# A change to a kernel

A Trainium2 kernel in raw Bass. Each change is traced through the code before it is run; then its result is given, and at the end why.

## The inputs

From the reference program:

~~~python
D_MODEL = 2048
BATCH = 1
SEQ = 256
DEPTH = 1
HEAD_DIM = 64
ATTN_HEADS = D_MODEL // 128
KV_HEADS = ATTN_HEADS // 4
Q_DIM = ATTN_HEADS * HEAD_DIM
KV_DIM = KV_HEADS * HEAD_DIM
WINDOW = 128
ATTN_BLOCK = 128
ROPE_THETA = 10000.0
D_INNER = D_MODEL
SSM_HEAD_DIM = 64
SSM_HEADS = D_INNER // SSM_HEAD_DIM
SSM_GROUPS = 4
D_STATE = 128
CONV_WIDTH = 4
CHUNK = 128
CONV_DIM = D_INNER + 2 * SSM_GROUPS * D_STATE
FFN_HIDDEN = -(-(8 * D_MODEL) // (3 * 256)) * 256
PLE_DIM = 256
IN_DIM = Q_DIM + 2 * KV_DIM + D_INNER + CONV_DIM + SSM_HEADS + 2 * D_MODEL
NORM_EPS = 1e-6
SSM_NORM_EPS = 1e-5
ATTN_WIDTH = D_MODEL // 2
N_Q_HEADS = ATTN_WIDTH // HEAD_DIM
N_KV_HEADS = N_Q_HEADS // 4
GQA_GROUP = N_Q_HEADS // N_KV_HEADS
N_BRANCH = 3
CMP_LEN = 32
CMP_STRIDE = 16
CMP_OVERLAP = CMP_LEN // CMP_STRIDE
SLC_LEN = 64
SLC_TOPK = 16
WINDOW_2 = 512
Q_BLOCK = 64
CONV_CHANNELS = D_MODEL - ATTN_WIDTH
CONV_TAPS = 31
D_MIX = ATTN_WIDTH + CONV_CHANNELS
FFN_CONV_TAPS = 3
def setup_inputs(seed=0):
    out = dict(first_inputs(seed))
    for name, value in second_inputs(seed + 1).items():
        if name != "x":
            out[name + "_2"] = value
    return out
def setup_inputs(seed=0):
    import zlib
    import numpy as np
    out = dict(_drawn_inputs(seed))
    spreads = {}
    factors = {'conv_b': 3.386,
     'd_skip': 3.203,
     'sinks': 7.612,
     'g_ple': 6.527,
     'mix_norm_g_2': 5.321,
     'cmp_pos_2': 2.846,
     'conv_b_2': 20.484,
     'conv_ln_g_2': 18.064,
     'conv_ln_b_2': 37.871,
     'ffn_norm_g_2': 3.89,
     'ffn_conv_b_2': 22.066,
     'final_norm_g_2': 22.075}
    for name, (base, spread) in spreads.items():
        noise = np.random.default_rng([zlib.crc32(name.encode()), seed]).standard_normal(out[name].shape)
        drawn = base * np.exp(spread * noise) if base else spread * noise
        out[name] = __import__('jax').numpy.asarray(drawn.astype(out[name].dtype))
    for name, factor in factors.items():
        out[name] = (out[name] * factor).astype(out[name].dtype)
    return out
~~~

## The kernel

This version passes the check below. Parts that the changes do not touch are left out, as marked.

~~~python
from collections import deque
import numpy as np
import concourse.bass as bass
from concourse import mybir
F32 = mybir.dt.float32
F32R = mybir.dt.float32r
I32 = mybir.dt.int32
ALU = mybir.AluOpType
ACT = mybir.ActivationFunctionType
AXX = mybir.AxisListType.X
ADD, SUB, MUL, MAX, MIN = ALU.add, ALU.subtract, ALU.mult, ALU.max, ALU.min
P = 128
T = 256
# ... lines 14 to 23 left out
LATE = 3
# ... lines 25 to 32 left out
SSD_END = max(SSD.values())
# ... lines 34 to 57 left out
        self.sem = nc.alloc_semaphore(name)
        self.n = len(names) or 1
        self.place = {s: j + 1 for j, s in enumerate(names)}
    def at(self, i, s=None):
        return i * self.n + (self.place[s] if s is not None else self.n)
# ... lines 63 to 66 left out
        self.plan, self.todo, self.live, self.width = plan, deque(), [], 1
# ... lines 68 to 78 left out
        for stage in list(self.live):
# ... lines 80 to 94 left out
def stage(name, i, n, late=0, gaps=()):
    out = [None] * late
    for ph in range(n):
        out.append(ph)
        if ph in gaps:
            out.append(None)
    return (name, i, out)
class Unit:
    def __init__(self, w, row0, nk, c0, rhs, ev, i, nc=256, more=0, nat=False, gens=(), gens2=(), before=(), mid=(),
                 banks=(0, 1, 2), pace=1, hold=0, k0=0, mode="one", quick=False):
        self.w, self.row0, self.nk, self.c0, self.rhs, self.ev, self.i = w, row0, nk, c0, rhs, ev, i
        self.nc, self.nat, self.gens, self.gens2 = nc, nat, list(gens), list(gens2)
# ... lines 107 to 109 left out
        self.before, self.mid, self.banks, self.pace, self.hold, self.k0 = before, mid, banks, pace, hold, k0
# ... lines 111 to 114 left out
def all_units():
    us = []
    add = lambda *p, **k: us.append(Unit(*p, **k))
    order = lambda i: "turn" if i else "joint"
    wide = (0, 1, 2, 3)
    for i in range(4):
        add("w_in", 0, 16, 256 * i, "U1", "ev_q", i, mode=order(i), mid=(("norm", 0, 0),) if i == 0 else (), hold=QHOLD if i == 0 else 0,
            banks=(3, 4) if i == 1 else (0, 1, 2),
            gens=([stage("rotary", 0, 3)] if i == 0 else []) + [stage("rope_q", i, 2)])
    add("w_in", 0, 16, 1024, "U1", "ev_k", 0, mode="turn", gens2=[stage("full_u1", 0, 4)], gens=[stage("rope_k", 0, 2), stage("rope_k", 1, 2)])
    add("w_in", 0, 16, 1280, "U1", "ev_v", 0, nc=288, more=6656, nat=True, mode="nat",
        gens=[2] + [attn1_stage(t, LATE if t == 1 else 0) for t in range(8)] + [1, stage("cums", 0, 2)])
    for i in range(12):
        add("w_in", 0, 16, 3584 + 256 * i, "U1", "ev_xbc", i, mode="full" if i < FULL_XBC else "turn",
            gens2=([2] if i == 0 else []) + [stage("conv4", i, 5)] + ([stage("dt", 0, 2)] if i == 0 else [1] if i == 11 else []))
    for i in range(8):
        add("w_in", 0, 16, 6688 + 256 * i, "U1", "ev_ga", i, mode="turn", before=("side",) if i == 0 else (),
            gens=[stage("ssd", g, SSD_END + 1) for g in range(4)] if i == 0 else ())
        add("w_attn_br", 0, 8, 256 * i, "AT", "ev_oa", i, mode="turn")
    for i in range(8):
        add("w_in", 0, 16, 1536 + 256 * i, "U1", "ev_z", i, mode="turn", banks=wide if i >= ZSIDE else (0, 1, 2),
            before=("side",) if i == ZSIDE else ())
    for i in range(8):
        add("w_in", 0, 16, 8736 + 256 * i, "U1", "ev_gs", i, mode="turn", banks=wide, mid=(("norm", 1, 0),) if i == 0 else (),
            hold=HOLD if i == 0 else 0)
    for i in range(8):
        add("w_ssd_br", 0, 16, 256 * i, "YH", "ev_os", i, mode=order(i), banks=wide)
    for i in range(8):
        add("w_o", 0, 16, 256 * i, "MH", "ev_h", i, mode=order(i), banks=wide)
    for half in range(2):
        for i in range(11):
            first = half == 0 and i == 0
            add("w_gate", 0, 16, 256 * (11 * half + i), "F1", "ev_g1", 11 * half + i, banks=wide, mode=order(11 * half + i),
                mid=(("norm", 2, 0),) if first else (), hold=HOLD if first else 0)
            add("w_up", 0, 16, 256 * (11 * half + i), "F1", "ev_u1", 11 * half + i, banks=wide, mode="turn")
        for i in range(8):
            if half and i == 3:
                us[-2].mid = (("load_p", 0, 0),)
                for j in range(8):
                    add("w_ple_proj", 0, 2, 256 * j, "PH", "ev_pp", j, banks=wide)
            add("w_down", 2816 * half, 22, 256 * i, "G1", "ev_h", 8 + 8 * half + i, banks=wide, k0=22 * half,
                mode=order(i))
    for i in range(8):
        add("w_ple_gate", 0, 16, 256 * i, "P1H", "ev_pg", i, mode=order(i), mid=(("norm", 3, 0),) if i == 0 else (),
# ... lines 159 to 161 left out
    for what in MIXER:
        name, i = what[0], int(what[1]) if what[1:2].isdigit() else 0
        opts = what[1:]
        k = dict(banks=(2, 0, 1) if three else (0, 1), before=())
# ... lines 166 to 173 left out
        if first:
            mid, k["hold"] = (("load_pos", 0, 0), ("join", 0, 0)), HOLD
# ... lines 176 to 179 left out
        if first is False and second:
            fu = [stage("full_u2", 0, 4)]
        else:
            fu = []
        second, first = first, False
        if name == "a":
            add("w_in_2", 0, 16, 2608 + 256 * i, "U2", "ev_ca", i, gens=fu, **k)
# ... lines 187 to 193 stand in the diff
            if i == 0:
                add("w_in_2", 0, 16, 1792, "U2", "ev_v2", 0, nat=True, **{**k, "mode": "one"})
            else:
                add("w_in_2", 0, 16, 1792 + 512, "U2", "ev_v2", 1, nc=304, nat=True, **{**k, "mode": "nat"})
        elif name == "q":
# ... lines 199 to 201 left out
            add("w_in_2", 0, 16, 256 * i, "U2", "ev_q2", i,                 gens=[attn2_stage(2 * i, 0), attn2_stage(2 * i + 1, 2 if i == 0 else 0)], **k)
        elif name == "x":
            for i in range(8):
                add("w_out_2", 1024, 8, 256 * i, "MXC", "ev_add", i, banks=(0, 1), before=k["before"] if i == 0 else (), quick=k["quick"])
        elif name == "y":
            for i in range(8):
                add("w_out_2", 0, 8, 256 * i, "MXA", "ev_h", 24 + i, mode="turn", banks=wide, before=k["before"] if i == 0 else (), quick=k["quick"])
    for half in range(2):
        for i in range(11):
            first = half == 0 and i == 0
            add("w_up_2", 0, 16, FFN + 256 * (11 * half + i), "F2", "ev_g2", 11 * half + i, banks=wide, mode=order(11 * half + i),
                mid=(("norm", 5, 0),) if first else (), hold=HOLD if first else 0)
            add("w_up_2", 0, 16, 256 * (11 * half + i), "F2", "ev_u2", 11 * half + i, banks=wide, mode="turn")
        for i in range(8):
            add("w_down_2", 2816 * half, 22, 256 * i, "G2", "ev_h" if not half else "ev_fin",
                32 + i if not half else i, banks=wide, k0=22 * half, mode=order(i))
    return us
def pieces(us):
    subs, gb, joins = [], 0, 0
    for n, u in enumerate(us):
# ... lines 222 to 227 left out
        if u.mode not in ("one", "full"):
# ... lines 229 to 233 left out
            u.join = None
            if u.mode != "nat" and u.ev not in ("ev_h", "ev_fin"):
                u.join = joins
# ... lines 237 to 240 left out
    a = next(s for s, x in enumerate(subs) if us[x[0]].rhs == "U2")
# ... lines 242 to 244 left out
    at, size = [], {}
# ... lines 246 to 275 left out
        for kind, t, ph in reversed(plan):
# ... lines 277 to 333 left out
def hybrid_block_kernel(nc, a, out):
# ... lines 335 to 339 left out
    def place(name, shape, dt=F32, at=None):
        n = 4
        for s in shape[1:]:
            n *= s
        if at is None:
            at = top[0]
            top[0] += (n + 31) // 32 * 32
        return nc.alloc_sbuf_tensor_at(name, shape, dt, offset=at)
# ... lines 348 to 350 left out
    at_ah = top[0]
# ... lines 352 to 373 left out
    W2 = nc.alloc_sbuf_tensor_at("W2C", [64, 2, 64], F32, offset=at_nat + 1408)
# ... lines 375 to 379 left out
    XS = place("XS", [P, 16, T], at=at_ch)
# ... lines 381 to 386 left out
    BCT = place("BCT", [P, 8, T], at=sc)
# ... lines 388 to 404 left out
    bg = at_big + 32768
    VN2 = place("VN2", [P, 2, 2, T], at=bg)
    VC = place("VC", [15, T], at=bg + 4096)
    KDC = place("KDC", [P, 4, 15], at=bg + 5120)
# ... lines 409 to 420 stand in the diff
    PPT = place("PPT", [P, 2, T], at=at_ch)
    PHL = place("PHL", [P, 2, 512], F32R, at=at_ch + 2048)
    PR = place("PR", [P, 16, T], at=at_ch + 8192)
    PS = nc.alloc_psum_tensor("PS", [P, 8, 512], F32)
    by_dist = nc.dram_tensor("bias_by_distance", [512, 16], F32).ap()
    by_head = nc.dram_tensor("bias_by_head", [16, 512], F32).ap()
    by_query = nc.dram_tensor("bias_by_query", [P, 16, 512], F32).ap()
# ... lines 428 to 435 left out
    def two(ap):
        return ap.unsqueeze(1).broadcast_to([ap.shape[0], 2, ap.shape[1]])
    def four(ap):
        return ap.unsqueeze(1).broadcast_to([ap.shape[0], 4, ap.shape[1]])
    def tail(ap, n):
        return ap.unsqueeze(ap.ndim).broadcast_to(list(ap.shape) + [n])
    def bank(b):
        return PS[:, b, :].rearrange("p (m t) -> p m t", m=2)
    def tiles(u, c0):
        lo, hi = u.pair
        if hi == lo + 1:
            return [(slice(0, 2), PS[:, lo:hi + 1, c0:c0 + T])]
        return [(slice(m, m + 1), PS[:, u.pair[m]:u.pair[m] + 1, c0:c0 + T]) for m in range(2)]
# ... lines 449 to 472 left out
    sinks, dtb, alog = ROW[:, 0:16], ROW[:, 16:48], ROW[:, 48:80]
    NSK = SM[:, 0:16]
    DT, AN, NCS, DSE = NAT[:, 0], NAT[:, 1], NAT[:, 2], NAT[:, 3, 0, :]
# ... lines 476 to 482 stand in the diff
        return nc.alloc_semaphore("landed_" + name)
# ... lines 484 to 496 stand in the diff
            self.hi_made, self.lo_made = steps(name + "_hi"), steps(name + "_lo")
        def hi(self, k):
            return self.t[:, self.base + k, 0:T]
# ... lines 500 to 503 left out
    A = {"U1": Acts("u1", AHt, 0), "AT": Acts("at", BIGt, 0), "YH": Acts("yh", BIGt, 0), "MH": Acts("mh", AHt, 0),
         "F1": Acts("f1", CHt, 0), "G1": Acts("g1", BIGt, 0), "P1H": Acts("p1h", AHt, 0), "PH": Acts("ph", PHL, 0),
         "U2": Acts("u2", BIGt, 0), "MXA": Acts("mxa", AHt, 0), "MXC": Acts("mxc", AHt, 8), "F2": Acts("f2", CHt, 0),
# ... lines 507 to 514 left out
    evq_d, evk_d, evv_a = steps("ev_q"), steps("ev_k"), steps("ev_v", "c0", "c1")
# ... lines 516 to 533 left out
    g1_d, g1_a, u1_d = steps("gate1_d", "z", "g"), steps("gate1_a"), steps("up1_d", "u", "m")
    pp_a = steps("ple_proj")
    pg_d, pg_a, sqb_a, sqb_d = steps("ple_d", "a", "c", "h"), steps("ple_a"), steps("final_squares", "m0", "m1"), steps(
        "final_squares_added")
# ... lines 538 to 545 stand in the diff
    q2_d = steps("ev_q2")
    gt_d, gt_a = steps("gate_d"), steps("gate_a", "c0", "c1", "tanh")
    cv_d = [steps(f"conv31_d{m}") for m in range(2)]
    scc_d = steps("conv_sums")
    x_again, h_kept, h_again = dma("x_again"), dma("h_kept"), dma("h_again")
    full_a = {"U1": steps("full_u1"), "U2": steps("full_u2")}
# ... lines 552 to 561 left out
                  *[f"e1{i}" for i in range(4)], "ptc", *[f"p1{i}" for i in range(4)], "pt1") for u in range(2)]
    add_d = steps("conv_half_added")
    g2_d, g2_a, u2_d = steps("gate2_d", "z", *[f"t{k}{m}" for k in (1, 2) for m in range(2)], "g"), steps(
        "gate2_a", "t00", "t01", "th"), steps("up2_d", "z", *[f"t{k}{m}" for k in (1, 2) for m in range(2)], "m")
# ... lines 566 to 572 stand in the diff
    def end_of(ev, i):
        return ends[ev, i]
    ln_after, attn2_after, odd, lnp = {}, {}, None, None
    for kind, i, ph in plan:
# ... lines 577 to 588 left out
    def sync_program(e):
# ... lines 590 to 593 left out
        for kind, s, _ in plan:
            if kind == "load_w1":
                e.wait_ge(sub_done.sem, end_of("ev_pg", 7))
                e.dma_start(W1[s][:, :, :].rearrange("p l e -> p (l e)"), a["cmp_w1"][s]).then_inc(w1_in[s], 16)
            elif kind == "load_bias":
                e.wait_ge(query_out, 16 * 8)
                e.wait_ge(pg_d.sem, pg_d.at(7, "c"))
                e.dma_start(BM[:, :, :], bass.AP(by_query.tensor, 127, [[16 * 512 - 1, P], [512, 16], [1, T]])).then_inc(
                    bm_in, 16)
# ... lines 603 to 618 left out
    def pool_program(e):
        for z in Z:
            e.memset(z[:, :, 0:30], 0.0).then_inc(pad.sem)
# ... lines 622 to 627 left out
        e.dma_start(ROW[:, :], a["rows"].partition_broadcast(P)).then_inc(row_in, 16)
        e.dma_start(MK1[:, :], a["mask1"]).then_inc(mask_in, 16)
        def lookup():
            rel = a["rel"].tensor
            e.wait_ge(neg_made.sem, 1)
            for j in range(2):
                e.dma_start(bass.AP(by_dist.tensor, 2048 * j, [[P, 16], [1, P]]), NEGT[:, :]).then_inc(dist_out, 16)
                e.dma_start(by_head[:, 256 + P * j:256 + P * (j + 1)], NEGT[:, :]).then_inc(head_out, 16)
            e.dma_start(by_dist[256:272, :], a["rel"][0:16, :]).then_inc(dist_out, 16)
            e.dma_start(by_head[:, 240:256], a["rel_near"]).then_inc(head_out, 16)
            for b, d0, n in RUNS:
                e.dma_start(by_dist[256 + d0:256 + d0 + n, :], bass.AP(rel, 16 * b, [[0, n], [1, 16]])).then_inc(
                    dist_out, 16)
                e.dma_start(by_head[:, 256 - d0 - n:256 - d0], a["rel_turned"][:, 31 - b, 0:n]).then_inc(
                    head_out, 16)
            e.wait_ge(head_out, 16 * N_LOOKUPS)
            for c in range(8):
                if c:
                    e.wait_ge(query_out, 16 * c)
                e.dma_start(by_query[16 * c:16 * (c + 1), :, 0:384],
                            bass.AP(by_head.tensor, 0, [[0, 16], [512, 16], [1, 384]])).then_inc(query_out, 16)
            e.wait_ge(dist_out, 16 * N_LOOKUPS)
            for c in range(15):
                src = bass.AP(by_dist.tensor, (256 - 16 * c - 31) * 16, [[16, P], [P * 16, 2], [1, 16]])
                e.dma_start(CBI[:, :, :].rearrange("p (b n) h -> p b n h", b=2)[:, :, c, :], src).then_inc(cbi_in, 16)
        def load_p(i, ph):
            e.wait_ge(sub_done.sem, end_of("ev_u1", 21))
# ... lines 655 to 664 stand in the diff
            u = units[n]
            if u.ev == "ev_v":
                e.wait_ge(sub_done.sem, u.end)
                lookup()
            if u.ev == "ev_xbc" and u.i == FULL_XBC - 1:
                e.wait_ge(sub_done.sem, u.end)
# ... lines 671 to 677 stand in the diff
    def tensor_program(e):
        def mm(o, l, r, start=True, stop=True):
            return e.matmul(o, l, r, start=start, stop=stop, skip_group_check=True)
        begun = set()
        held_bank = {}
        after_heads = set()
        def emptied(n):
            u = units[n]
            if u.mode in ("joint", "turn") and u.join is not None:
                e.wait_ge(joined.sem, joined.at(u.join))
            elif u.ev == "ev_v":
                e.wait_ge(dt_d.sem, dt_d.at(0, "x1"))
            else:
                st, step = EMPTIED[u.ev]
                e.wait_ge(st.sem, st.at(u.i, step))
                if u.ev == "ev_v2" and u.i == 1:
                    e.wait_ge(gt_a.sem, gt_a.at(0, "c1"))
        def bank_free(n, b):
            prev = held_bank.get(b)
            held_bank[b] = n
# ... lines 698 to 701 left out
            emptied(prev)
            if b == 2 and units[n].rhs == "MXA" and b not in after_heads:
                e.wait_ge(A["MXA"].lo_made.sem, 8)
                after_heads.add(b)
        def sub(s, part):
# ... lines 707 to 709 left out
            rows = range(c) if part is None else range(c // 2) if part == 0 else range(c // 2, c)
# ... lines 711 to 713 left out
            here = (u.rhs, u.mode == "full", u.k0, k + rows[0])
            new = here not in begun
            begun.add(here)
            if u.mode == "full":
                if not part:
                    e.wait_ge(raw_in[s % NRAW], 16 * (s // NRAW + 1))
                if new:
                    e.wait_ge(full_a[u.rhs].sem, k + rows[-1] + 1)
                w = RAW[s % NRAW][:, :].rearrange("p (t n) -> p t n", n=256)
                for t in rows:
# ... lines 724 to 829 left out
        def attn1(t, ph):
# ... lines 831 to 851 left out
            elif ph == 3:
                e.wait_ge(a1_a[u].sem, a1_a[u].at(i, "pt"))
                e.wait_ge(evv_a.sem, evv_a.at(0, "c1"))
# ... lines 855 to 874 left out
        def ssd(g, ph):
# ... lines 876 to 894 left out
            def decays(n):
# ... lines 896 to 901 left out
                for i in range(4):
                    tok = mm(PS[:, bb, i * P:(i + 1) * P], AN[:, c, h0 + i:h0 + i + 1].broadcast_to([P, P]),
# ... lines 904 to 933 left out
        def join(i, _):
# ... lines 935 to 939 left out
            mm(o[:, 0:T], mat("ones"), SQB[:, 1, :], False, True)
            for c in range(2):
                mm(o[:, T + c:T + c + 1], SQB[:, 0, c * P:(c + 1) * P], mat("ones")[:, 0:1], False, False)
# ... lines 943 to 966 stand in the diff
                e.wait_ge(cp_d.sem, cp_d.at(0, "c1"))
# ... lines 968 to 974 stand in the diff
            if ph:
                return
            e.wait_ge(k2_d.sem, k2_d.at(br))
            if br == 0:
                e.wait_ge(cp_d.sem, cp_d.at(1, "c1"))
# ... lines 980 to 982 left out
            for t in range(2):
                for hp in range(2):
                    tok = mm(PS[:, 5 + t, hp * T:(hp + 1) * T], mat(f"dup{hp}"), KTC[:, t, :])
# ... lines 986 to 991 left out
        def ln(_, ph):
# ... lines 993 to 1008 left out
            elif ph == 2:
                after_odd(2)
                e.wait_ge(ln_d.sem, ln_d.at(0, "rec"))
                for b in range(2):
                    tok = mm(o[:, b * P:(b + 1) * P], RS2[:, b:b + 1].broadcast_to([P, P]), mat("ident"), b == 0, b == 1)
                tok.then_inc(ln_pe.sem)
        def attn2(t, ph):
# ... lines 1016 to 1041 left out
            if ph == ATTN2["sc0"]:
# ... lines 1043 to 1050 left out
                else:
                    e.wait_ge(cp_d.sem, cp_d.at(1, "gt"))
# ... lines 1053 to 1066 left out
            if ph == ATTN2["o0"]:
                e.wait_ge(ac.sem, ac.at(i, "pt0"))
                e.wait_ge(v2_a.sem, v2_a.at(0, "c1"))
# ... lines 1070 to 1100 left out
        todo = dict(sub=sub, norm=norm, rope_q=rope_q, rope_k=rope_k, attn1=attn1, cums=cums, ssd=ssd,
                    join=join, compress=compress, dup_k2=dup_k2, ln=ln, attn2=attn2)
        for kind, i, ph in plan:
# ... lines 1104 to 1106 left out
    def scalar_program(e):
# ... lines 1108 to 1110 left out
        e.wait_ge(pad.sem, 1)
# ... lines 1112 to 1137 left out
        def full_u2(_, ph):
# ... lines 1139 to 1142 left out
            for k in range(4 * ph, 4 * ph + 4):
                e.wait_ge(A["U2"].lo_made.sem, k + 1)
                af(H[:, k, :], H[:, k, :], ACT.Copy, scale=G12[:, k:k + 1]).then_inc(full_a["U2"].sem)
# ... lines 1146 to 1227 left out
        def conv4(i, ph):
# ... lines 1229 to 1233 left out
            elif ph == 4:
                e.wait_ge(c4_d.sem, c4_d.at(i, "tc"))
                dst = XS[:, 2 * i:2 * i + 2, :] if i < 8 else BCT[:, 2 * (i - 8):2 * (i - 8) + 2, :]
                af(dst, TC[:, :, :], ACT.Copy, scale=0.5).then_inc(c4_a.sem)
# ... lines 1238 to 1259 left out
                e.wait_ge(ssd_pe.sem, ssd_pe.at(g, "st"))
# ... lines 1261 to 1380 left out
        def load_p(_, __):
            x = A["PH"]
            e.wait_ge(p_in, 16)
# ... lines 1384 to 1410 left out
        def join(_, __):
# ... lines 1412 to 1417 left out
        def ev_cg(n, u):
            i = u.i
            e.wait_ge(cg_d.sem, cg_d.at(i, "a"))
            af(TA[:, :, :], TA[:, :, :], ACT.Tanh, scale=0.5).then_inc(cg_a.sem)
        def compress(kv, ph):
            if ph == 1:
                e.wait_ge(cp_d.sem, cp_d.at(kv, "gt"))
                if kv:
                    e.wait_ge(cp_pe.sem, cp_pe.at(0, "w2"))
                af(GCM[:, :], GTM[:, :], ACT.Tanh, scale=0.5).then_inc(cp_a.sem)
        def ev_v2(n, u):
# ... lines 1429 to 1431 left out
            if br == 0:
                e.wait_ge(cp_pe.sem, cp_pe.at(1, "w1"))
# ... lines 1434 to 1437 left out
            e.wait_ge(cp_pe.sem, cp_pe.at(1, "w2"))
            for c in range(2):
                af(GAT[:, c, :], tokens(u, c, T, T + 48), ACT.Copy, scale=RU[:, T + c:T + c + 1]).then_inc(gt_a.sem)
            e.wait_ge(gt_a.sem, gt_a.at(0, "c1"))
            af(GAT[:, :, :], GAT[:, :, :], ACT.Tanh, scale=0.5).then_inc(gt_a.sem)
        def attn2(t, ph):
# ... lines 1444 to 1459 left out
            def turned(br):
# ... lines 1461 to 1465 left out
                else:
                    e.wait_ge(cp_pe.sem, cp_pe.at(1, "w1"))
# ... lines 1468 to 1487 left out
            if ph == ATTN2["out"]:
                x = A["MXA"]
                if t == 0:
                    e.wait_ge(cp_pe.sem, cp_pe.at(1, "w2"))
# ... lines 1492 to 1585 left out
        def evac(n, ph):
# ... lines 1587 to 1591 left out
        todo = dict(split=split, seed=seed, norm=norm, sum_x=sum_x, rotary=rotary, dt=dt,
                    full_u1=full_u1, full_u2=full_u2, attn1=attn1, cums=cums, conv4=conv4,
                    ssd=ssd, load_p=load_p, join=join, compress=compress, attn2=attn2, ln=ln,
                    evac=evac)
        for kind, i, ph in plan:
# ... lines 1597 to 1600 left out
    def vector_program(e):
        def tt(o, x, y, op):
            return e.tensor_tensor(o, x, y, op)
        def ts(o, x, s1, s2, o0, o1=None):
            if o1 is None:
                return e.tensor_scalar(o, x, s1, None, o0)
            return e.tensor_scalar(o, x, s1, s2, o0, o1)
# ... lines 1608 to 1613 left out
        def join_halves(u, o):
            e.wait_ge(far_out.sem, far_out.at(u.join))
# ... lines 1616 to 1618 left out
            e.wait_ge(joined.sem, joined.at(u.join))
# ... lines 1620 to 1637 left out
        def norm(j, _, eps=1e-6):
            r = RB[(0, 1, 0, 1, 0, 0, 1)[j]]
            e.wait_ge(nrm_pe.sem, j + 1)
            ts(r[:, :], PS[:, 7, 0:T + 2], 1.0 / D, 1e-5 if j == 1 else eps, MUL, ADD).then_inc(nrm_d.sem)
# ... lines 1642 to 1646 left out
        def rotary(_, ph):
# ... lines 1648 to 1651 left out
            c1, c2 = 6.25, 0.033203125
            c3 = float(np.float32(np.round((2 * np.pi - c1 - c2) * 2 ** 27) / 2 ** 27))
            c4 = float(np.float32(2 * np.pi - c1 - c2 - c3))
            if ph == 0:
# ... lines 1656 to 1658 left out
                ts(ang, ang, vec("invf"), None, MUL).then_inc(rot_d.sem)
                e.wait_ge(rot_d.sem, 2)
                ts(kk, ang, float(np.float32(1 / (2 * np.pi))), big, MUL, ADD).then_inc(rot_d.sem)
                e.wait_ge(rot_d.sem, 3)
                ts(kk, kk, -big, None, ADD).then_inc(rot_d.sem)
            elif ph == 1:
# ... lines 1665 to 1671 left out
                ts(r0, r0, lim, -lim, MIN, MAX).then_inc(rot_d.sem)
            else:
                e.wait_ge(rot_d.sem, 9)
                ts(kk, r0, -1.0, None, MUL).then_inc(rot_d.sem)
# ... lines 1676 to 1678 left out
                ts(kk, kk, -1.0, float(np.float32(np.pi / 2)), MUL, ADD).then_inc(rot_d.sem)
                e.wait_ge(row_in, 16)
                ts(NSK, sinks, -1.0, None, MUL).then_inc(rot_d.sem)
# ... lines 1682 to 1715 left out
        def attn1(t, ph):
# ... lines 1717 to 1720 left out
            if ph == 0:
# ... lines 1722 to 1730 left out
                for b, c0, c1 in HALVES:
                    e.tensor_reduce(NM[:, :, b], SX[:, :, c0:c1], AXX, MAX, negate=True).then_inc(d.sem)
# ... lines 1733 to 1743 left out
        def ev_v(n, u):
            e.wait_ge(nrm_d.sem, nrm_d.at(0, "rn"))
            e.wait_ge(row_in, 16)
            e.wait_ge(evv_a.sem, evv_a.at(0, "c1"))
            for c in range(2):
                stt(DT[:, c, :], tokens(u, c, T, T + 32), rn(0, c), dtb, MUL, ADD).then_inc(dt_d.sem)
        def dt(_, ph):
            x, ax, e_, s_, q_, w_ = DT, NAT[:, 4], NAT[:, 5], NAT[:, 6], NAT[:, 7], AN
            st = dt_d.sem
            if ph == 0:
                e.wait_ge(st, 2)
                ts(ax, x, -1.0, None, MUL).then_inc(st)
# ... lines 1756 to 1759 left out
            ts(s_, e_, 2.0, None, ADD).then_inc(st)
# ... lines 1761 to 1767 left out
            ts(w_, q_, 1.0 / 17, 1.0 / 15, MUL, ADD).then_inc(st)
            for j, c in enumerate((13, 11, 9, 7, 5, 3, 1)):
# ... lines 1770 to 1772 left out
                ts(w_, w_, 1.0 / c, None, ADD).then_inc(st)
            e.wait_ge(st, 23)
            tt(w_, w_, s_, MUL).then_inc(st)
            ts(x, x, 0.0, None, MAX).then_inc(st)
# ... lines 1777 to 1780 left out
        def cums(_, ph):
            if ph:
                o = PS[:, 7, :]
                e.wait_ge(cum_pe.sem, 1)
                ts(NCS, o[:, 0:64].rearrange("p (c h) -> p c h", c=2), -1.0, None, MUL).then_inc(cum_d.sem)
                e.wait_ge(cum_d.sem, cum_d.at(0, "ncs"))
                tt(DSE, o[:, 64:96], NCS[:, 0, :], ADD).then_inc(cum_d.sem)
        def ev_xbc(n, u):
            i = u.i
            z = Z[i % 2][:, :, 30:286]
            if i < 2:
                e.wait_ge(pad.sem, i + 1)
# ... lines 1793 to 1800 left out
        def conv4(i, ph):
# ... lines 1802 to 1813 left out
            for k in (2 * ph, 2 * ph + 1):
                for m in range(2):
                    c = 2 * i + m
                    x = z[:, m, 27 + k:27 + k + T]
                    if k == 0:
                        ts(TA[:, m, :], x, vec("cw", 4 * c), vec("cb", c), MUL, ADD).then_inc(c4_d.sem)
# ... lines 1820 to 1961 left out
        def load_p(_, __):
# ... lines 1963 to 1990 left out
        def join(_, __):
# ... lines 1992 to 2000 left out
            ts(ta, ta, 1e-6, None, ADD).then_inc(st)
# ... lines 2002 to 2005 left out
        def ev_ca(n, u):
            i = u.i
            if i:
                e.wait_ge(cg_d.sem, cg_d.at(i - 1, "z"))
# ... lines 2010 to 2013 left out
            tt(TC[:, :, :], bank(u.bank), two(RU[:, 0:T]), MUL).then_inc(ca_d.sem)
        def ev_cg(n, u):
            i, z = u.i, ZC[u.i]
            if i:
                e.wait_ge(cg_d.sem, cg_d.at(i - 1, "c"))
            e.wait_ge(sub_done.sem, u.end)
            tt(TA[:, :, :], bank(u.bank), two(RU[:, 0:T]), MUL).then_inc(cg_d.sem)
            e.wait_ge(cg_a.sem, i + 1)
            e.wait_ge(ca_d.sem, i + 1)
            stt(TC[:, :, :], TA[:, :, :], 1.0, TC[:, :, :], ADD, MUL).then_inc(cg_d.sem)
            if i == 1:
                e.wait_ge(jn_pe.sem, 1)
            elif i >= 2:
                e.wait_ge(cp_pe.sem, cp_pe.at(1, "w1"))
                e.memset(z[:, :, 0:30], 0.0).then_inc(pad.sem)
            e.wait_ge(cg_d.sem, cg_d.at(i, "c"))
            ts(z[:, :, 30:286], TC[:, :, :], 0.5, None, MUL).then_inc(cg_d.sem)
# ... lines 2031 to 2055 stand in the diff
                return
            if ph == 1:
# ... lines 2058 to 2064 stand in the diff
                ts(GCM[:, :], GCM[:, :], 0.5, None, MUL).then_inc(st)
# ... lines 2066 to 2075 stand in the diff
        def ev_k2(n, u):
# ... lines 2077 to 2083 stand in the diff
            if ph:
                e.wait_ge(dk_pe.sem, br + 1)
                for t in range(2):
                    e.tensor_copy(KD2[:, br, 2 * t:2 * t + 2, :], bank(5 + t)).then_inc(dk_d.sem)
# ... lines 2088 to 2090 left out
        def ev_v2(n, u):
            if u.i:
                e.wait_ge(gt_a.sem, gt_a.at(0, "tanh"))
                ts(GAT[:, :, :], GAT[:, :, :], 0.5, 0.5, MUL, ADD).then_inc(gt_d.sem)
        def conv31(i, ph):
            z, nd, n0 = ZC[i], 31, 31 * i
            ks = [k for k in range(nd) if (k + 2) // 3 == ph]
            if ph == 0:
                e.wait_ge(cg_d.sem, cg_d.at(i, "z"))
                e.wait_ge(pad.sem, i + 1)
                if i == 0:
                    ts(vec("lng", 0, 16), vec("lng", 0, 16), 0.5, None, MUL).then_inc(hg_d.sem)
            for k in ks:
                for m in range(2):
                    c, st = 2 * i + m, cv_d[m].sem
                    x, o = z[:, m, k:k + T], CC[c][:, :]
                    if k == 0:
                        ts(o, x, vec("cw2", 31 * c), vec("cb2", c), MUL, ADD).then_inc(st)
# ... lines 2109 to 2121 left out
        def ln(_, ph):
# ... lines 2123 to 2125 left out
            if ph == 0:
                e.wait_ge(ln_pe.sem, ln_pe.at(0, "sum"))
                e.wait_ge(cg_d.sem, cg_d.at(3, "c"))
                ts(mean, PS[:, 7, 0:T], 1.0 / 1024, None, MUL).then_inc(st)
# ... lines 2130 to 2132 left out
            elif ph == 1:
                e.wait_ge(ln_pe.sem, ln_pe.at(0, "q7"))
                ts(rs, PS[:, 7, 0:2], 1.0 / 1024, 1e-6, MUL, ADD).then_inc(st)
# ... lines 2136 to 2141 left out
            elif ph > 3:
                for i in (2 * (ph - 4), 2 * (ph - 4) + 1):
# ... lines 2144 to 2146 left out
                    else:
                        e.wait_ge(cg_d.sem, cg_d.at(3, "z"))
# ... lines 2149 to 2151 left out
        def attn2(t, ph):
# ... lines 2153 to 2157 left out
            def scores(br):
                e.wait_ge(pe.sem, pe.at(i, f"sc{br}"))
                if br == 0:
# ... lines 2161 to 2165 left out
                    else:
                        e.wait_ge(bm_in, 16)
                        e.wait_ge(cbi_in, 15 * 16)
                tt(SX[:, :, 0:128], PS[:, S0:S0 + 2, 0:128], BM[:, 2 * t:2 * t + 2, 128:256], ADD).then_inc(d.sem)
                tt(SX[:, :, 128:384], PS[:, S0:S0 + 2, 128:384], BM[:, 2 * t:2 * t + 2, :], ADD).then_inc(d.sem)
                for (b, c0, c1), s in zip(HALVES, ("ma", "mb")):
                    e.wait_ge(d.sem, d.at(i, f"{s}{br}"))
                    e.tensor_reduce(NM[:, :, b], SX[:, :, c0:c1], AXX, MAX, negate=True).then_inc(d.sem)
# ... lines 2174 to 2183 left out
            if ph == ATTN2["ca"]:
# ... lines 2185 to 2198 left out
                ts(CM, CM, -1e29, None, ALU.is_gt).then_inc(d.sem)
# ... lines 2200 to 2278 left out
        ends_of_units = dict(ev_q=ev_q, ev_k=ev_k, ev_v=ev_v, ev_xbc=ev_xbc, ev_oa=ev_oa,
                             ev_gs=ev_gs, ev_os=ev_os, ev_h=ev_h, ev_g1=ev_g1, ev_u1=ev_u1, ev_ca=ev_ca,
                             ev_cg=ev_cg, ev_cmp=ev_cmp, ev_k2=ev_k2, ev_q2=ev_q2, ev_v2=ev_v2, ev_add=ev_add,
                             ev_g2=ev_g2, ev_u2=ev_u2, ev_fin=ev_fin)
        def evac(n, ph):
# ... lines 2284 to 2288 left out
        todo = dict(split=split, seed=seed, norm=norm, sum_x=sum_x, rotary=rotary, rope_q=rope_q,
                    rope_k=rope_k, attn1=attn1, cums=cums, conv4=conv4, ssd=ssd, load_p=load_p, join=join,
                    dt=dt, scc=scc, compress=compress, dup_k2=dup_k2, conv31=conv31, ln=ln, attn2=attn2, evac=evac)
        for kind, i, ph in plan:
# ... lines 2293 to 2296 left out
        ts(r, PS[:, 7, 0:2], 1.0 / D, 1e-6, MUL, ADD).then_inc(nrm_d.sem)
# ... lines 2298 to 2327 left out
def _constants():
# ... lines 2329 to 2337 left out
    for hp in range(2):
        e = np.zeros((P, P), np.float32)
        e[hp * 64 + i % 64, i] = 1.0
        dup.append(e)
    rdup = [(rot[:, hp * 64 + i % 64]).copy() for hp in range(2)]
    triu = (i[:, None] <= i[None, :]).astype(np.float32)
    negt = np.where(i[:, None] <= i[None, :], 0.0, NEG).astype(np.float32)
    mats = [rot, rdup[0], rdup[1], triu, negt, dup[0], dup[1], eye, np.ones((P, P), np.float32)]
    mats = np.ascontiguousarray(np.concatenate(mats, 1))
    cur = np.where(i[None, :] <= i[:, None], 0.0, NEG)
    prev = np.where(i[None, :] > i[:, None], 0.0, NEG)
    mask1 = np.concatenate([cur, prev, cur], 1).astype(np.float32)
    invf = (np.float32(10000.0) ** (-np.arange(32, dtype=np.float32) * np.float32(2.0) / np.float32(64))).astype(
        np.float32)
    return mats, mask1, invf[i % 32][:, None]
def _stream(x):
    us = all_units()
    subs = pieces(us)
    at, size = weight_places(us, subs)
    flat = {w: np.empty(s, np.float32) for w, s in size.items()}
    for (n, ms, k, c), o in zip(subs, at):
        u = us[n]
        c0, nc = (u.c0, u.nc) if len(ms) == 2 else (u.c0 + ms[0] * P, P)
        r0 = u.row0 + k * P
        rows = x[u.w][0][r0:r0 + c * P]
        piece = rows[:, c0:c0 + nc]
        if u.more:
            piece = np.concatenate([rows[:, c0:c0 + 256], rows[:, u.more:u.more + nc - 256]], 1)
        flat[u.w][o:o + piece.size].reshape(P, c, nc)[:] = piece.reshape(c, P, nc).transpose(1, 0, 2)
    return flat
def kernel(**inputs):
    import concourse.bacc as bacc
    from concourse.bass_utils import run_bass_kernel_spmd
    x = {k: np.asarray(v) for k, v in inputs.items()}
    mats, mask1, invf = _constants()
    dsk = np.repeat(x["d_skip"][0], 64).reshape(16, P).T
    parts = dict(
# ... lines 2375 to 2380 left out
    arrays = {
        "xT": x["x"][0].T,
        "pT": x["p"][0, 0].T,
        "positions": x["positions"].reshape(1, 256),
        "mats": mats,
        "mask1": mask1,
        "vecs": np.concatenate([parts[n] for n, _ in VECS], 1),
        "rows": np.concatenate([x["sinks"][0], x["dt_bias"][0], x["a_log"][0]])[None, :],
        "rel": x["rel_bias_2"],
# ... lines 2390 to 2397 stand in the diff
    feed, args = {}, {}
    for name, v in arrays.items():
        v = np.ascontiguousarray(v)
# ... lines 2401 to 2405 left out
    return np.ascontiguousarray(r.results[0]["out_T"].T).reshape(1, T, D)
~~~

## The check

Each version is built for the chip and then run in the instruction-level simulator with its race detector on. The run must end, and the outputs must be finite and agree with the reference within bounds. A version can fail by a data race, a semaphore race, a deadlock, NaN or inf, wrong values, a read of memory that it has not written, or a refusal by the build. The simulator fills memory that was never written with NaN and refuses most reads of bytes that still belong to an earlier tile.

## Change 1, to the kernel above

~~~diff
--- before.py
+++ after.py
@@ -187,7 +187,7 @@
         elif name == "g":
             add("w_in_2", 0, 16, 3632 + 256 * i, "U2", "ev_cg", i, gens=fu, gens2=[stage("conv31", i, 11)] + ([stage("scc", j, 1) for j in range(3)] if i == 2 else []) + ([stage("ln", 0, LN_END)] if i == 3 else []), **k)
         elif name == "m":
-            add("w_in_2", 0, 16, 1024 + 256 * i, "U2", "ev_cmp", i, gens=fu + [stage("compress", i, 3, 1)], **k)
+            add("w_in_2", 0, 16, 1024 + 256 * i, "U2", "ev_cmp", i, gens=fu + [stage("compress", i, 3, 0, (0,))], **k)
         elif name == "k":
             add("w_in_2", 0, 16, 1536 + 512 * i, "U2", "ev_k2", i, gens=fu + [stage("dup_k2", i, 2)], **k)
         elif name == "v":
@@ -409,12 +409,12 @@
     SX2 = [place("SX2a", [P, 2, 384], at=bg + 5376), place("SX2b", [P, 2, 384], at=at_x)]
     PT2 = [place("PT2a", [P, 2, 384], at=bg + 8448), place("PT2b", [P, 2, 384], at=at_x + 3072)]
     SCM = [place("SCMa", [P, 2, 2, 15], at=bg + 11520), place("SCMb", [P, 2, 2, 15], at=at_x + 6144)]
-    BLK = [place("BLK0", [P, 16, 60], at=bg), place("BLK1", [P, 16, 60], at=bg + 5376)]
+    XC = [place("XC0", [P, 4, T], at=bg), place("XC1", [P, 4, T], at=bg + 4096)]
     KTC = place("KTC", [P, 2, T], at=bg + 9216)
-    PSC = place("PSC", [P, 2, 32], at=bg + 11264)
-    GCM = place("GCM", [64, 60], at=bg + 11776)
-    GTM = place("GTM", [64, 60], at=bg + 12032)
-    W1 = [place("W1K", [P, 32, 64], at=at_ah), place("W1V", [P, 32, 64], at=at_ah + 8192)]
+    GCM = place("GCM", [64, 64], at=bg + 11776)
+    GTM = place("GTM", [64, 64], at=bg + 12032)
+    GPB = place("GPB", [64, 1], at=bg + 11264)
+    W1 = [place("W1K", [P, 16, 64], at=at_ah), place("W1V", [P, 16, 64], at=at_ah + 4096)]
     CC = [place(f"CC{i}", [P, T], at=at_ah + (8 + i) * 2048 + 1024) for i in range(8)]
     Z2, Z3 = place("Z2", [P, 2, 286], at=at_ah + 4 * 2048), place("Z3", [P, 2, 286], at=at_ah + 6 * 2048)
     ZC = Z + [Z2, Z3]
@@ -476,7 +476,6 @@
     SQB = Z[1][:, :, 30:286]
     SCC = SQA[:, 0, :]
     RX, RU = RB[0], RB[1]
-    KTC_T = 2 * T
     def steps(name, *names):
         return Steps(nc, name, *names)
     def dma(name):
@@ -484,13 +483,14 @@
     raw_in = [dma(f"raw{i}") for i in range(NRAW)]
     g_in, cv_in, mats_in, mask_in, row_in, pos_in = (dma(n) for n in ("g_mix", "cv", "mats", "mask", "row", "pos"))
     x_in = [dma(f"x{i}") for i in range(4)]
-    dist_out, head_out, query_out, cbi_in, bm_in, p_in, pos_k_in, pos_v_in, w2_in = (
-        dma(n) for n in ("by_distance", "by_head", "by_query", "cbi", "bm", "p", "pos_lo", "pos_hi", "w2"))
+    dist_out, head_out, query_out, cbi_in, bm_in, p_in, w2_in = (
+        dma(n) for n in ("by_distance", "by_head", "by_query", "cbi", "bm", "p", "w2"))
+    xc_in = [dma("blocks_k"), dma("blocks_v")]
     neg_made = steps("neg_made")
     w1_in = [dma("w1k"), dma("w1v")]
     stored = dma("out")
     split_hi, split_lo, sub_done = steps("split_hi"), steps("split_lo"), steps("sub_done")
-    pad, blank = steps("pad"), steps("blank")
+    pad = steps("pad")
     class Acts:
         def __init__(self, name, tensor, base, n=16):
             self.t, self.base, self.n = tensor, base, n
@@ -538,8 +538,8 @@
     jn_pe, jn_d, jn_a = steps("join_pe"), steps("join_d", "rr", "ms", "eps", "rec", "ru"), steps("join_root")
     sh_d, rx_a = steps("scaled_h"), steps("rx_kept")
     ca_d, cg_d, cg_a = steps("conv_a_d"), steps("conv_gate_d", "a", "c", "z"), steps("conv_gate_a")
-    cmp_d = steps("compress_in", "k", "b00", "b01", "b10", "b11")
-    cp_pe, cp_d, cp_a = steps("compress_pe", "w1", "w2"), steps("compress_d", "gt", "g", "half", "c0", "c1"), steps(
+    cmp_d = steps("compress_in")
+    cp_pe, cp_d, cp_a = steps("compress_pe", "w1", "w2"), steps("compress_d", "pb", "gt", "g", "half", "c0", "c1"), steps(
         "compress_a")
     k2_d, v2_a = steps("ev_k2"), steps("ev_v2", "c0", "c1")
     dk_pe, dk_d = steps("dup_k2_pe"), steps("dup_k2_d", "t0", "t1")
@@ -566,7 +566,7 @@
     u2_a = steps("up2_a", "t00", "t01")
     fin_d, gained, res_d = steps("fin_added", "near", "far"), steps("gained"), steps("result")
     EMPTIED = {"ev_h": (h_d, None), "ev_pp": (pp_a, None),
-               "ev_ca": (ca_d, None), "ev_cg": (cg_d, "a"), "ev_cmp": (cmp_d, "k"), "ev_k2": (k2_d, None),
+               "ev_ca": (ca_d, None), "ev_cg": (cg_d, "a"), "ev_cmp": (cmp_d, None), "ev_k2": (k2_d, None),
                "ev_v2": (v2_a, "c1"), "ev_xbc": (evx_d, None), "ev_q2": (q2_d, None), "ev_add": (add_d, None),
                "ev_fin": (fin_d, None)}
     ends = {(u.ev, u.i): u.end for u in units}
@@ -655,10 +655,17 @@
             e.dma_start(PPT[:, :, :], a["pT"].rearrange("(t p) n -> p t n", p=P)).then_inc(p_in, 16)
         def load_pos(i, ph):
             e.wait_ge(sub_done.sem, end_of("ev_h", 23))
-            for b in BLK:
-                e.memset(b[:, :, :], 0.0).then_inc(blank.sem)
-            e.dma_start(PSC[0:64, :, :], a["cmp_posT"]).then_inc(pos_k_in, 16)
-            e.dma_start(PSC[64:128, :, :], a["cmp_posT"]).then_inc(pos_v_in, 16)
+            for kv in range(2):
+                e.dma_start(XC[kv][:, :, 240:256], a["cmp_posT"][kv]).then_inc(xc_in[kv], 16)
+        def compress(kv, ph):
+            if ph:
+                return
+            e.wait_ge(cmp_d.sem, cmp_d.at(kv))
+            for hp in range(2):
+                for half in range(2):
+                    dst = XC[kv][64 * half:64 * half + 64, :, 0:240].rearrange("p (t h) n -> p t h n", h=2)
+                    e.dma_start(dst[:, :, hp, :], KTC[64 * hp:64 * hp + 64, :, 16 * half:16 * half + 240]).then_inc(
+                        xc_in[kv], 16)
         def join(i, ph):
             e.dma_start(W2[:, 0:2, :], a["cmp_w2"].rearrange("k d e -> d k e")).then_inc(w2_in, 16)
         def evac(n, _):
@@ -671,7 +678,7 @@
                 for i in range(2):
                     src = a["xT"][1024 * i:1024 * (i + 1), :].rearrange("(t p) n -> p t n", p=P)
                     e.dma_start(H[:, 8 * i:8 * i + 8, :], src).then_inc(x_again, 16)
-        todo = dict(load_p=load_p, load_pos=load_pos, join=join, evac=evac)
+        todo = dict(load_p=load_p, load_pos=load_pos, join=join, evac=evac, compress=compress)
         for kind, i, ph in plan:
             if kind in todo:
                 todo[kind](i, ph)
@@ -943,24 +950,25 @@
                 tok = mm(o[:, T + c:T + c + 1], SQB[:, 1, c * P:(c + 1) * P], mat("ones")[:, 0:1], False, True)
             tok.then_inc(jn_pe.sem)
         def compress(kv, ph):
-            if ph < 2:
-                if ph == 0:
-                    e.wait_ge(cmp_d.sem, cmp_d.at(kv, "b11"))
-                    e.wait_ge(w1_in[kv], 16)
-                    if kv == 0:
-                                                emptied(held_bank[3])
-                    else:
-                        e.wait_ge(cp_d.sem, cp_d.at(0, "gt"))
-                for l in range(16 * ph, 16 * ph + 16):
-                    tok = mm(PS[0:64, 3, 0:60], W1[kv][:, l, :], BLK[ph][:, l - 16 * ph, :], l == 0, l == 31)
-                if ph:
-                    tok.then_inc(cp_pe.sem)
+            if ph == 0:
+                return
+            if ph == 1:
+                e.wait_ge(xc_in[kv], 5 * 16)
+                e.wait_ge(w1_in[kv], 16)
+                if kv == 0:
+                    emptied(held_bank[3])
+                else:
+                    e.wait_ge(cp_d.sem, cp_d.at(0, "gt"))
+                blocks = XC[kv][:, :, :].rearrange("p h (n l) -> p h n l", l=16)
+                for l in range(16):
+                    tok = mm(PS[0:64, 3, 0:64], W1[kv][:, l, :], blocks[:, :, :, l], l == 0, l == 15)
+                tok.then_inc(cp_pe.sem)
             elif kv == 0:
                 e.wait_ge(cp_d.sem, cp_d.at(0, "half"))
                 e.wait_ge(w2_in, 16)
                 e.wait_ge(ssd_a.sem, ssd_a.at(3, "stg"))
                 for hh in range(2):
-                    tok = mm(PS[hh * 64:hh * 64 + 64, 5, 0:60], W2[:, 0, :], GCM[:, :])
+                    tok = mm(PS[hh * 64:hh * 64 + 64, 5, 0:64], W2[:, 0, :], GCM[:, :])
                 tok.then_inc(cp_pe.sem)
             else:
                 e.wait_ge(cp_d.sem, cp_d.at(1, "half"))
@@ -968,7 +976,7 @@
                 for t in range(2):
                     for hp in range(2):
                         c = (2 * t + hp) * 64
-                        g = GCM[:, hp * 30 + t * 15:hp * 30 + t * 15 + 15]
+                        g = GCM[:, (2 * t + hp) * 16:(2 * t + hp) * 16 + 15]
                         tok = mm(PS[0:15, 5, c:c + 64], g, W2[:, 1, :])
                 tok.then_inc(cp_pe.sem)
         def dup_k2(br, ph):
@@ -2031,25 +2039,11 @@
         def ev_cmp(n, u):
             kv = u.i
             if kv:
-                e.wait_ge(cmp_d.sem, cmp_d.at(0, "b11"))
+                e.wait_ge(xc_in[0], 5 * 16)
             else:
                 e.wait_ge(jn_d.sem, jn_d.at(0, "ru"))
-                e.wait_ge(blank.sem, 2)
             e.wait_ge(sub_done.sem, u.end)
             tt(KTC[:, :, :], bank(u.bank), two(RU[:, 0:T]), MUL).then_inc(cmp_d.sem)
-            if kv:
-                e.wait_ge(cp_pe.sem, cp_pe.at(0, "w1"))
-            else:
-                e.wait_ge(pos_k_in, 16)
-                e.wait_ge(pos_v_in, 16)
-            e.wait_ge(cmp_d.sem, cmp_d.at(kv, "k"))
-            for lh in range(2):
-                for hp in range(2):
-                    rows = slice(64 * hp, 64 * hp + 64)
-                    o = BLK[lh][rows, :, 30 * hp:30 * hp + 30].rearrange("p l (t n) -> p l t n", t=2)
-                    x = bass.AP(KTC, 64 * hp * KTC_T + 16 * lh, [[KTC_T, 64], [1, 16], [T, 2], [16, 15]])
-                    y = PSC[rows, kv, 16 * lh:16 * lh + 16].unsqueeze(2).unsqueeze(3).broadcast_to([64, 16, 2, 15])
-                    tt(o, x, y, ADD).then_inc(cmp_d.sem)
         def compress(kv, ph):
             st = cp_d.sem
             if ph == 0:
@@ -2058,7 +2052,9 @@
                 e.wait_ge(cp_pe.sem, cp_pe.at(kv, "w1"))
                 if kv:
                     e.wait_ge(st, cp_d.at(0, "half"))
-                e.tensor_copy(GTM[:, :], PS[0:64, 3, 0:60]).then_inc(st)
+                e.tensor_copy(GPB[:, :], PS[0:64, 3, 15:16]).then_inc(st)
+                e.wait_ge(st, cp_d.at(kv, "pb"))
+                ts(GTM[:, :], PS[0:64, 3, 0:64], GPB[:, :], None, ADD).then_inc(st)
                 e.wait_ge(cp_a.sem, kv + 1)
                 stt(GCM[:, :], GCM[:, :], 1.0, GTM[:, :], ADD, MUL).then_inc(st)
                 e.wait_ge(st, cp_d.at(kv, "g"))
@@ -2066,10 +2062,9 @@
             else:
                 e.wait_ge(cp_pe.sem, cp_pe.at(kv, "w2"))
                 if kv == 0:
-                    o = KDC[:, :, :].rearrange("p (t h) n -> p t h n", h=2)
-                    x = PS[:, 5, 0:60].rearrange("p (h t n) -> p t h n", h=2, t=2)
+                    x = PS[:, 5, 0:64].rearrange("p (h n) -> p h n", h=4)
                     for t in range(2):
-                        e.tensor_copy(o[:, t], x[:, t]).then_inc(st)
+                        e.tensor_copy(KDC[:, 2 * t:2 * t + 2, :], x[:, 2 * t:2 * t + 2, 0:15]).then_inc(st)
                 else:
                     e.tensor_copy(VC[:, 0:128], PS[0:15, 5, 0:128]).then_inc(st)
                     e.tensor_copy(VC[:, 128:T], PS[0:15, 5, 128:T]).then_inc(st)
@@ -2077,7 +2072,7 @@
             if u.i:
                 e.wait_ge(dk_pe.sem, 1)
             else:
-                e.wait_ge(cmp_d.sem, cmp_d.at(1, "b11"))
+                e.wait_ge(xc_in[1], 5 * 16)
             e.wait_ge(sub_done.sem, u.end)
             tt(KTC[:, :, :], bank(u.bank), two(RU[:, 0:T]), MUL).then_inc(k2_d.sem)
         def dup_k2(br, ph):
@@ -2390,8 +2385,8 @@
         "rel_near": x["rel_bias_2"][15::-1].T,
         "rel_turned": np.repeat(x["rel_bias_2"][::-1].T[:, :, None], max(n for _, _, n in RUNS), 2),
         **_stream(x),
-        "cmp_posT": x["cmp_pos_2"][0].transpose(2, 0, 1),
-        "cmp_w1": np.tile(x["cmp_w1_2"][0].reshape(2, 32, 64, 64).transpose(0, 2, 1, 3).reshape(2, 64, 2048), (1, 2, 1)),
+        "cmp_posT": np.tile(x["cmp_pos_2"][0].reshape(2, 2, 16, 64).transpose(0, 1, 3, 2).reshape(2, P, 1, 16), (1, 1, 4, 1)),
+        "cmp_w1": x["cmp_w1_2"][0].reshape(2, 2, 16, 64, 64).transpose(0, 1, 3, 2, 4).reshape(2, P, 1024),
         "cmp_w2": x["cmp_w2_2"][0],
     }
     nc = bacc.Bacc("TRN2", target_bir_lowering=False, num_devices=1)
~~~

### Trace

1. Hunks in order.
- Unit "m": the compress stage goes from `stage(..., 3, 1)` to `stage(..., 3, 0, (0,))`.
- SBUF: BLK and PSC go; XC0 and XC1, `[P, 4, T]`, at bg and bg+4096; GCM and GTM widen to 64 columns; GPB at bg+11264; W1K and W1V halve.
- KTC_T goes. Semaphores pos_k_in, pos_v_in and blank go; `xc_in[0..1]` arrive.
- Steps: cmp_d has one step per unit, cp_d gains "pb". EMPTIED for ev_cmp follows.
- Pool: load_pos writes the position columns; a new compress issues four DMAs per kv, and is added to todo.
- Tensor: compress phase 1 does 16 matmuls of 64 columns; W2 matmuls use 64 columns and new g slices.
- Vector: ev_cmp only scales; compress adds the GPB scalar; the KDC copies change; ev_k2 waits on `xc_in[1]`.
- Host: cmp_posT and cmp_w1 are re-laid.

2. Stage slots. With late=0 and gaps=(0,), `out` is [0, None, 1, 2]; before it was [None, 0, 1, 2]. Both have four slots. Pool acts in phase 0, Tensor in 1 and 2. Vector phase 0 falls under `if ph == 0: ... return`, as before.

3. Host layout. cmp_w1 reshaped (2, half, l, d, e), transposed to (2, half, d, l, e), gives (2, 128, 1024): partition 64*half+d, column 64*l+e. This fits W1 `[P, 16, 64]`, 4096 bytes, so W1V at at_ah+4096 touches W1K without overlap. cmp_posT becomes (2, 128, 4, 16), and `a["cmp_posT"][kv]` has the shape of `XC[kv][:, :, 240:256]`.

4. Arithmetic. XC row 64*half+d, head h, column j holds K[d, 16*half+j] for j in 0..239; half=1 reads KTC columns 16..255, in bounds. Viewed as (n, l), block n=0 takes tokens l and 16+l, block 14 takes 224+l and 240+l. Block 15 is the position vector. The sum over l=0..15 on 128 rows equals the old 32-term sum without position; column 15 is the position term. `ts(GTM, PS[0:64, 3, 0:64], GPB, None, ADD)` adds it. The values are right if XC is intact.

5. DMA shapes. The dst rearrange gives [64, 2, 2, 240]; `[:, :, hp, :]` is [64, 2, 240]; the source is [64, 2, 240]. Partitions come from dim 0 on both sides. The transfer crosses partitions for hp != half, which a DMA may do.

6. Counts on `xc_in[kv]`: one position DMA plus four block DMAs, 5*16=80. Every wait asks for exactly 80, so no partial count passes. The Trainium skill's DMA page warns about one semaphore shared by transfers in flight; only the full total is awaited, so the warning is met.

7. KTC reuse. ev_cmp(1) overwrites KTC after `xc_in[0]` reaches 80, when the kv=0 DMAs have finished. ev_k2(0) waits for `xc_in[1]` at 80. Both close.

8. GPB: `e.wait_ge(st, cp_d.at(kv, "pb"))` stands before its use as a scalar, so the same-engine read-after-write hazard is covered. For kv=1 its rewrite follows `cp_d.at(0, "half")`. GPB lies at bg+11264..11268, after KTC's end 9216+2048=11264. GCM is 11776..12032 and GTM 12032..12288: they touch without overlap. 32768+12288=45056, which is 22*2048, the size 22 G1 tiles need.

9. W2 outputs. kv=0: K=64, 64 columns, into bank 5; KDC takes `x[:, 2t:2t+2, 0:15]`, head-ordered. kv=1: g starts at 16*(2t+hp), 15 columns, same head order. Correct.

10. Do XC0 and XC1 share bytes with anything live? XC0 is bg..bg+4096, the range of VN2. Its writer ev_v2 holds `cp_pe.at(1, "w1")` for br 0, after both w1 chains. That closes. XC1 is bg+4096..bg+8192. VC is bg+4096..5120, written in compress(1, 2) after w2 of kv=1, so after XC1's last read. KDC is bg+5120..5360 and is not moved by the diff.

11. KDC by hand. XC1 head 1 starts at bg+4096+1024=bg+5120. KDC is 4*15*4=240 bytes, so it is exactly `XC1[:, 1, 0:60]`. The old BLK0 ended at bg+3840 and BLK1 began at bg+5376, leaving VC and KDC in the gap. The new XC1 fills that gap. KDC is written by Vector compress(0, 2) after `cp_pe.at(0, "w2")`, and nothing makes that write follow kv=1's w1.

12. Could it still come after the w1 of kv=1? cp_d counts six per kv: c0 and c1 of kv=0 are 5 and 6, "pb" of kv=1 is 7. Vector in compress(1, 1) waits for `cp_d.at(1, "pb")`=7, so compress(0, 2) must stand before compress(1, 1) in the plan. Tensor's compress(1, 1) waits only for `cp_d.at(0, "gt")`, `w1_in[1]` and `xc_in[1]`. No line delays KDC's write past the XC1 read.

13. Two placements remain. If Vector runs compress(0, 2) before ev_cmp(1), then KDC is written, ev_cmp(1) increments cmp_d to 2, Pool passes `cmp_d.at(1)` and the DMA for half 0, hp 1 (t=0), with its half 1 twin, writes XC1[:, 1, 0:240] over KDC. KDC's later attn2 scores see raw V values: finite and ordered. If ev_cmp(1) comes first, KDC's write and the DMA have no order: a data race.

14. Which placement? The scheduling lines and MIXER are left out. The compress stage needs four slots after unit m0; conv4 stages of five phases are attached one per same-sized xbc unit, so four slots plausibly fit before m1 has been computed and evacuated. That favours KDC written first, then overwritten. Later readers wait for `cp_d.at(1, "gt")`, behind the w1 that waited for the DMAs, so no race appears there.

15. Weighing. One fault is certain in kind: XC1 covers KDC while both are live. The likelier form is finite wrong compressed keys, hence wrong compressed scores; the lesser form is a race between Vector's KDC copy and the Pool DMA. The forecast is wrong values, with a data race as the alternative.

Verdict before the run: it gives wrong values (chance of passing: 5 in 100).

### Result

The version read memory that it had not written, or went out of bounds.

~~~text
RuntimeError: Attempt to read data for sbuf tensor KDC_117 (id: 74) accessed memory that's potentially conflicting with
  - XC1_125 (line 347, 
~~~

## Trying a fix

Steps 11 to 13 found this. The message, cut after "line 347,", refuses a read of KDC_117 because XC1_125 claims its bytes. A repair must keep XC1 off bg+5120..5360; moving XC1 keeps KDC clear of the attention buffers, provided that KTC and GPB make room.

~~~diff
--- before.py
+++ after.py
@@ -410,9 +410,9 @@
     PT2 = [place("PT2a", [P, 2, 384], at=bg + 8448), place("PT2b", [P, 2, 384], at=at_x + 3072)]
     SCM = [place("SCMa", [P, 2, 2, 15], at=bg + 11520), place("SCMb", [P, 2, 2, 15], at=at_x + 6144)]
-    XC = [place("XC0", [P, 4, T], at=bg), place("XC1", [P, 4, T], at=bg + 4096)]
-    KTC = place("KTC", [P, 2, T], at=bg + 9216)
+    XC = [place("XC0", [P, 4, T], at=bg), place("XC1", [P, 4, T], at=bg + 5376)]
+    KTC = place("KTC", [P, 2, T], at=bg + 9472)
     GCM = place("GCM", [64, 64], at=bg + 11776)
     GTM = place("GTM", [64, 64], at=bg + 12032)
-    GPB = place("GPB", [64, 1], at=bg + 11264)
+    GPB = place("GPB", [64, 1], at=bg + 4096)
     W1 = [place("W1K", [P, 16, 64], at=at_ah), place("W1V", [P, 16, 64], at=at_ah + 4096)]
     CC = [place(f"CC{i}", [P, T], at=at_ah + (8 + i) * 2048 + 1024) for i in range(8)]
~~~

XC1 now spans bg+5376..9472 and KTC 9472..11520, below GCM at 11776, so KDC is clear. GPB borrows VC's first word; VC is written after the w2 of kv=1, hence after GPB's last read. XC1 and KTC each reach 256 bytes further into PT2a, whose guards are mostly left out but already had to cover BLK1 and KTC. A fault in the new DMA ordering may still have been hidden, yet passing is likely. Chance of passing: 82 in 100.

The patched version passed the check.

The run confirms that the new placement passes the check; the patched version was not run on a chip. It cures the fault and gives up nothing of the change. The sentence "A repair must keep XC1 off bg+5120..5360" was too strict: moving `KDC` to bytes that are free, or ordering its copy after the last read of `XC1`, would also remove the fault. `GPB` now shares its word with `VC`, safely, because `VC` is written after "w2". The forecast's "each reach 256 bytes further" holds for `XC1` only against `BLK1`: against the failing version it reaches 1024 bytes into `PT2a`. That the guards on `PT2a` suffice was a guess at left-out lines.

## Why change 1 failed

The deciding rule comes from the check's description: most reads of bytes that belong to another tensor are refused, this one among them. Before the change only placement protected `KDC`; no printed wait keeps the staging writes of kv=1 out of the time between its copy and its reads. The message as printed does not name the write that took the bytes, and the schedule is left out. If the hp=1 DMA lands between the copy and the read, a chip would be harmed too: scaled V activations would replace the compressed keys.

The trace in hindsight. Steps 11 and 13 found the real fault with correct bytes, and step 14 favoured the order that fits the message. The wrong part is how step 13 turned it into an outcome: "KDC's later attn2 scores see raw V values: finite and ordered", which step 15 repeats as "The forecast is wrong values". It assumed that an ordered read of overwritten bytes goes through and is only compared at the end. Under the check's rule the first such read is refused before any output exists.

Step 14's plan order remains an estimate. The message fits it but does not print the schedule. The byte sums in steps 8 to 11 recount correctly, and the patched version, which changes three placements and no wait, passed.

To carry over. When a staging buffer grows or moves at a hand-placed offset, check its whole new span against every tensor that is live at the same time. If another tensor's write lands on a tensor's bytes between that tensor's write and its read, expect this simulator, which refuses most such reads, to refuse the read in most cases before any values are compared.
